# Start of the expert phase reordered: token count, gate weighing, first gather, gate transposes and the down-bias wait, with some renames

A Trainium2 kernel in raw Bass, reviewed for correctness before it was run.

## The reference

~~~python
import jax, jax.numpy as jnp
from jax import lax
import numpy as np
D_MODEL = 1024
BATCH = 1
SEQ = 256
DEPTH = 1
CHUNK = 64
N_MEM = 256
EPS = 1e-6
ROPE_THETA = 10000.0
RET_HEADS = 4
RET_DK = 64
RET_DV = 128
SWA_HEADS = 4
SWA_KV_HEADS = 2
SWA_DH = 64
SWA_WINDOW = 128
SWA_WIN_CHUNKS = SWA_WINDOW // CHUNK
MEM_HEADS = 4
MEM_DH = 64
N_EXPERTS = 32
TOP_K = 4
D_EXPERT = D_MODEL
SWIGLU_LIMIT = 7.0
SWIGLU_ALPHA = 1.702
MOE_BLOCK = 256
RET_QK_W = RET_HEADS * RET_DK
RET_V_W = RET_HEADS * RET_DV
SWA_Q_W = SWA_HEADS * SWA_DH
SWA_KV_W = SWA_KV_HEADS * SWA_DH
MEM_Q_W = MEM_HEADS * MEM_DH
MEM_KV_W = 2 * MEM_HEADS * MEM_DH
MIX_WIDTH = RET_V_W + SWA_Q_W + MEM_Q_W
IN_SPLITS = (RET_QK_W, RET_QK_W, RET_V_W, RET_V_W, SWA_Q_W, SWA_KV_W, SWA_KV_W, MEM_Q_W)
IN_WIDTH = RET_QK_W * 2 + RET_V_W * 2 + SWA_Q_W + SWA_KV_W * 2 + MEM_Q_W
kernel_name = "hybrid_retention_swa_memory_moe_block"
def rms_norm(x, g):
    xf = x.astype(jnp.float32)
    y = xf * lax.rsqrt(jnp.mean(xf * xf, axis=-1, keepdims=True) + EPS)
    return (y * g.astype(jnp.float32)).astype(x.dtype)
def rope_tables(positions, dim):
    inv = ROPE_THETA ** (-jnp.arange(0, dim, 2, dtype=jnp.float32) / dim)
    ang = positions.astype(jnp.float32)[..., None] * inv
    return jnp.cos(ang), jnp.sin(ang)
def apply_rope(x, cos, sin):
    x1, x2 = jnp.split(x.astype(jnp.float32), 2, axis=-1)
    c = cos[:, :, None, :]
    s = sin[:, :, None, :]
    return jnp.concatenate([x1 * c - x2 * s, x2 * c + x1 * s], axis=-1).astype(x.dtype)
def retention(q, k, v, g, positions):
    B, S = q.shape[0], q.shape[1]
    nc = S // CHUNK
    f32 = jnp.float32
    cos, sin = rope_tables(positions, RET_DK)
    q = apply_rope(q, cos, sin).astype(f32)
    k = apply_rope(k, cos, sin).astype(f32) * (RET_DK ** -0.5)
    log_gamma = jnp.log1p(-(2.0 ** (-5.0 - jnp.arange(RET_HEADS, dtype=f32))))
    idx = jnp.arange(CHUNK, dtype=f32)
    intra = jnp.exp(log_gamma[:, None, None] * jnp.abs(idx[:, None] - idx[None, :]))
    q_dec = jnp.exp(log_gamma[:, None] * (idx + 1.0)[None, :]).T
    k_dec = jnp.exp(log_gamma[:, None] * (CHUNK - 1.0 - idx)[None, :]).T
    chunk_dec = jnp.exp(log_gamma * CHUNK)
    qc = q.reshape(B, nc, CHUNK, RET_HEADS, RET_DK)
    kc = k.reshape(B, nc, CHUNK, RET_HEADS, RET_DK)
    vc = v.astype(f32).reshape(B, nc, CHUNK, RET_HEADS, RET_DV)
    scores = jnp.einsum('bnihd,bnjhd->bnhij', qc, kc) * intra
    o_intra = jnp.einsum('bnhij,bnjhe->bnihe', scores, vc)
    kv = jnp.einsum('bnjhd,bnjhe->bnhde', kc * k_dec[None, None, :, :, None], vc)
    def step(state, kv_n):
        return state * chunk_dec[None, :, None, None] + kv_n, state
    _, prev = lax.scan(step, jnp.zeros((B, RET_HEADS, RET_DK, RET_DV), f32), jnp.moveaxis(kv, 1, 0))
    prev = jnp.moveaxis(prev, 0, 1)
    o_inter = jnp.einsum('bnihd,bnhde->bnihe', qc * q_dec[None, None, :, :, None], prev)
    o = (o_intra + o_inter).reshape(B, S, RET_HEADS, RET_DV)
    o = o * lax.rsqrt(jnp.mean(o * o, axis=-1, keepdims=True) + EPS)
    o = jax.nn.silu(g.astype(f32)) * o
    return o.reshape(B, S, RET_V_W).astype(v.dtype)
def sliding_window_attention(q, k, v, q_gain, k_gain, sinks, positions):
    B, S = q.shape[0], q.shape[1]
    nc = S // CHUNK
    grp = SWA_HEADS // SWA_KV_HEADS
    f32 = jnp.float32
    cos, sin = rope_tables(positions, SWA_DH)
    q = apply_rope(rms_norm(q, q_gain), cos, sin)
    k = apply_rope(rms_norm(k, k_gain), cos, sin)
    qc = q.astype(f32).reshape(B, nc, CHUNK, SWA_KV_HEADS, grp, SWA_DH)
    kc = k.astype(f32).reshape(B, nc, CHUNK, SWA_KV_HEADS, SWA_DH)
    vc = v.astype(f32).reshape(B, nc, CHUNK, SWA_KV_HEADS, SWA_DH)
    pad = SWA_WIN_CHUNKS - 1
    pw = ((0, 0), (pad, 0), (0, 0), (0, 0), (0, 0))
    kp = jnp.pad(kc, pw)
    vp = jnp.pad(vc, pw)
    kb = jnp.concatenate([kp[:, w:w + nc] for w in range(SWA_WIN_CHUNKS)], axis=2)
    vb = jnp.concatenate([vp[:, w:w + nc] for w in range(SWA_WIN_CHUNKS)], axis=2)
    logits = jnp.einsum('bnihgd,bnjhd->bnhgij', qc, kb) * (SWA_DH ** -0.5)
    key_chunk = (jnp.arange(nc)[:, None] - pad
                 + (jnp.arange(SWA_WIN_CHUNKS * CHUNK) // CHUNK)[None, :])
    valid = key_chunk >= 0
    logits = jnp.where(valid[None, :, None, None, None, :], logits, -jnp.inf)
    sink = sinks.astype(f32).reshape(SWA_KV_HEADS, grp)[None, None, :, :, None, None]
    m = jnp.maximum(jnp.max(logits, axis=-1, keepdims=True), sink)
    p = jnp.exp(logits - m)
    attn = p / (jnp.sum(p, axis=-1, keepdims=True) + jnp.exp(sink - m))
    o = jnp.einsum('bnhgij,bnjhd->bnihgd', attn, vb)
    return o.reshape(B, S, SWA_Q_W).astype(v.dtype)
def memory_attention(q, mk, mv, q_gain, k_gain):
    B, S = q.shape[0], q.shape[1]
    f32 = jnp.float32
    qn = rms_norm(q, q_gain).astype(f32)
    kn = rms_norm(mk, k_gain).astype(f32)
    logits = jnp.einsum('bshd,bmhd->bhsm', qn, kn) * (MEM_DH ** -0.5)
    attn = jax.nn.softmax(logits, axis=-1)
    o = jnp.einsum('bhsm,bmhd->bshd', attn, mv.astype(f32))
    return o.reshape(B, S, MEM_Q_W).astype(mv.dtype)
def moe_ffn(h, w_router, b_router, w_up, b_up, w_down, b_down):
    B, S, D = h.shape
    T = B * S
    TK = T * TOP_K
    ht = h.reshape(T, D)
    logits = (ht @ w_router + b_router).astype(jnp.float32)
    top_val, top_idx = lax.top_k(logits, TOP_K)
    gates = jax.nn.softmax(top_val, axis=-1)
    flat_e = top_idx.reshape(TK).astype(jnp.int32)
    flat_t = jnp.arange(TK, dtype=jnp.int32) // TOP_K
    flat_g = gates.reshape(TK)
    order = jnp.argsort(flat_e)
    se = flat_e[order]
    counts = jnp.zeros((N_EXPERTS,), jnp.int32).at[flat_e].add(1)
    starts = jnp.cumsum(counts) - counts
    padded = ((counts + MOE_BLOCK - 1) // MOE_BLOCK) * MOE_BLOCK
    pad_ends = jnp.cumsum(padded)
    pad_starts = pad_ends - padded
    dest = pad_starts[se] + (jnp.arange(TK, dtype=jnp.int32) - starts[se])
    n_rows = ((TK + MOE_BLOCK - 1) // MOE_BLOCK) * MOE_BLOCK + N_EXPERTS * MOE_BLOCK
    n_blocks = n_rows // MOE_BLOCK
    row_tok = jnp.full((n_rows,), T, jnp.int32).at[dest].set(flat_t[order])
    row_gate = jnp.zeros((n_rows,), jnp.float32).at[dest].set(flat_g[order])
    block_e = jnp.minimum(
        jnp.searchsorted(pad_ends, jnp.arange(n_blocks, dtype=jnp.int32) * MOE_BLOCK, side='right'),
        N_EXPERTS - 1).astype(jnp.int32)
    h_pad = jnp.concatenate([ht, jnp.zeros((1, D), ht.dtype)], axis=0)
    def expert_block(args):
        e, tok, gate = args
        xb = h_pad[tok]
        hu = xb @ w_up[e] + b_up[e]
        x_glu, x_lin = jnp.split(hu, 2, axis=-1)
        x_glu = jnp.minimum(x_glu, SWIGLU_LIMIT)
        x_lin = jnp.clip(x_lin, -SWIGLU_LIMIT, SWIGLU_LIMIT)
        act = x_glu * jax.nn.sigmoid(SWIGLU_ALPHA * x_glu) * (x_lin + 1.0)
        y = act @ w_down[e] + b_down[e]
        return y * gate[:, None].astype(y.dtype)
    y = lax.map(expert_block, (block_e, row_tok.reshape(n_blocks, MOE_BLOCK),
                               row_gate.reshape(n_blocks, MOE_BLOCK)))
    out = jax.ops.segment_sum(y.reshape(n_rows, D), row_tok, num_segments=T + 1)[:T]
    return out.reshape(B, S, D).astype(h.dtype)
def setup_inputs(seed: int = 0) -> dict:
    key = jax.random.key(seed)
    ks = jax.random.split(key, 24)
    f32 = jnp.float32
    nrm = lambda k, shape, s: jax.random.normal(k, shape, f32) * s
    gain = lambda k, shape: 1.0 + 0.02 * jax.random.normal(k, shape, f32)
    x = jax.random.normal(ks[0], (BATCH, SEQ, D_MODEL), f32)
    mem = jax.random.normal(ks[1], (BATCH, N_MEM, D_MODEL), f32)
    offsets = jax.random.randint(ks[2], (BATCH, 1), 0, 64, dtype=jnp.int32) * CHUNK
    positions = (offsets + jnp.arange(SEQ, dtype=jnp.int32)[None, :]).astype(jnp.int32)
    return {
        "x": x,
        "mem": mem,
        "positions": positions,
        "g_mix": gain(ks[3], (DEPTH, D_MODEL)),
        "g_mem": gain(ks[4], (DEPTH, D_MODEL)),
        "w_in": nrm(ks[5], (DEPTH, D_MODEL, IN_WIDTH), D_MODEL ** -0.5),
        "w_mem_kv": nrm(ks[6], (DEPTH, D_MODEL, MEM_KV_W), D_MODEL ** -0.5),
        "swa_q_gain": gain(ks[7], (DEPTH, SWA_DH)),
        "swa_k_gain": gain(ks[8], (DEPTH, SWA_DH)),
        "swa_sinks": nrm(ks[9], (DEPTH, SWA_HEADS), 0.5),
        "mem_q_gain": gain(ks[10], (DEPTH, MEM_DH)),
        "mem_k_gain": gain(ks[11], (DEPTH, MEM_DH)),
        "w_out": nrm(ks[12], (DEPTH, MIX_WIDTH, D_MODEL), MIX_WIDTH ** -0.5),
        "g_ffn": gain(ks[13], (DEPTH, D_MODEL)),
        "w_router": nrm(ks[14], (DEPTH, D_MODEL, N_EXPERTS), D_MODEL ** -0.5),
        "b_router": nrm(ks[15], (DEPTH, N_EXPERTS), 0.01),
        "w_up": nrm(ks[16], (DEPTH, N_EXPERTS, D_MODEL, 2 * D_EXPERT), D_MODEL ** -0.5),
        "b_up": nrm(ks[17], (DEPTH, N_EXPERTS, 2 * D_EXPERT), 0.01),
        "w_down": nrm(ks[18], (DEPTH, N_EXPERTS, D_EXPERT, D_MODEL), D_EXPERT ** -0.5),
        "b_down": nrm(ks[19], (DEPTH, N_EXPERTS, D_MODEL), 0.01),
    }
def reference(x, mem, positions, g_mix, g_mem, w_in, w_mem_kv, swa_q_gain, swa_k_gain, swa_sinks,
              mem_q_gain, mem_k_gain, w_out, g_ffn, w_router, b_router, w_up, b_up, w_down, b_down):
    B, S = x.shape[0], x.shape[1]
    split_at = []
    acc = 0
    for w in IN_SPLITS[:-1]:
        acc += w
        split_at.append(acc)
    for l in range(DEPTH):
        h = rms_norm(x, g_mix[l])
        proj = h @ w_in[l]
        rq, rk, rv, rg, sq, sk, sv, mq = jnp.split(proj, split_at, axis=-1)
        mkv = rms_norm(mem, g_mem[l]) @ w_mem_kv[l]
        mk, mv = jnp.split(mkv, 2, axis=-1)
        n_mem = mem.shape[1]
        o_ret = retention(rq.reshape(B, S, RET_HEADS, RET_DK), rk.reshape(B, S, RET_HEADS, RET_DK),
                          rv.reshape(B, S, RET_HEADS, RET_DV), rg.reshape(B, S, RET_HEADS, RET_DV),
                          positions)
        o_swa = sliding_window_attention(sq.reshape(B, S, SWA_HEADS, SWA_DH),
                                         sk.reshape(B, S, SWA_KV_HEADS, SWA_DH),
                                         sv.reshape(B, S, SWA_KV_HEADS, SWA_DH),
                                         swa_q_gain[l], swa_k_gain[l], swa_sinks[l], positions)
        o_mem = memory_attention(mq.reshape(B, S, MEM_HEADS, MEM_DH),
                                 mk.reshape(B, n_mem, MEM_HEADS, MEM_DH),
                                 mv.reshape(B, n_mem, MEM_HEADS, MEM_DH),
                                 mem_q_gain[l], mem_k_gain[l])
        x = x + jnp.concatenate([o_ret, o_swa, o_mem], axis=-1) @ w_out[l]
        x = x + moe_ffn(rms_norm(x, g_ffn[l]), w_router[l], b_router[l], w_up[l], b_up[l],
                        w_down[l], b_down[l])
    return x
_drawn_inputs = setup_inputs
def setup_inputs(seed=0):
    import zlib
    import numpy as np
    out = dict(_drawn_inputs(seed))
    spreads = {}
    factors = {'g_mem': 7.977,
     'swa_q_gain': 19.191,
     'swa_k_gain': 27.685,
     'swa_sinks': 8.0,
     'mem_q_gain': 6.196,
     'mem_k_gain': 5.577,
     'b_up': 36.727,
     'b_down': 42.49,
     'g_ffn': 4.505,
     'b_router': 7.242}
    for name, (base, spread) in spreads.items():
        noise = np.random.default_rng([zlib.crc32(name.encode()), seed]).standard_normal(out[name].shape)
        drawn = base * np.exp(spread * noise) if base else spread * noise
        out[name] = __import__('jax').numpy.asarray(drawn.astype(out[name].dtype))
    for name, factor in factors.items():
        out[name] = (out[name] * factor).astype(out[name].dtype)
    return out
~~~

## The kernel before

This version passed the check below.

Parts that the change does not touch are left out, as marked.

~~~python
from contextlib import ExitStack
import numpy as np
import concourse.bass as bass
from concourse import mybir
P = 128
CHUNK = 64
EPS = 1e-6
ROPE_THETA = 10000.0
RET_HEADS, RET_DV = 4, 128
SWA_HEADS, SWA_KV_HEADS = 4, 2
MEM_HEADS = 4
DH = 64
TOP_K = 4
LIMIT = 7.0
ALPHA = 1.702
SCALE = DH ** -0.5
MASKED = -1e30
FAR = 1e9
SLOTS = 64
RING = 8
SLOT_COLS = 4096
F32 = mybir.dt.float32
I32 = mybir.dt.int32
U32 = mybir.dt.uint32
ALU = mybir.AluOpType
ACT = mybir.ActivationFunctionType
AX_X = mybir.AxisListType.X
TWO_PI_HI = 6.28125
TWO_PI_MID = float(np.float32(np.round((2 * np.pi - TWO_PI_HI) * 2.0 ** 20) / 2.0 ** 20))
TWO_PI_LO = float(np.float32(2 * np.pi - TWO_PI_HI - TWO_PI_MID))
ROUND = 12582912.0
PI = float(np.float32(np.pi)) - 2.0 ** -22
CONST_WIDTHS = {"ident": P, "inv": DH // 2, "band": 6, "iota": SLOTS, "before": P, "half": 2, "row": 18, "dist": 3 * P}
CONST_FIRST = P + DH // 2
CONST_AT = {}
CONST_COLS = 0
# ... lines 37 to 39 left out
DIST_AT = CONST_AT["dist"][0]
ROW_WIDTHS = {"swa_q": DH, "swa_k": DH, "mem_q": DH, "mem_k": DH, "sinks": SWA_HEADS, "b_router": 32}
ROW_AT = {}
ROW_COLS = 0
# ... lines 44 to 46 left out
def shape_constants(n_experts):
    c = np.zeros((P, CONST_COLS), np.float32)
    def put(name, a):
        lo, hi = CONST_AT[name]
        c[:a.shape[0], lo:hi] = a
    p = np.arange(P)
    put("ident", np.eye(P))
# ... lines 54 to 69 left out
    put("row", p[:, None] % n_experts - 2.0 * pair[None, :])
    return c
def layer_kernel(nc, x, mem, positions, norm_gains, w_in, w_mem_kv, small_params, w_out, w_router, w_up, b_up,
                 w_down, b_down, constants, out):
    _, S, D = x.shape
    E = w_router.shape[2]
    F = w_down.shape[2]
    TILES = S // P
    KD = D // P
    KF = F // P
    PAIRS = E // 2
    BLOCKS = S // SLOTS
    N = 512
    MQ_BANKS = RV_BANKS = RET_O_BANKS = (2, 7)
    MEMT_BANKS = MIXED_BANKS = (0, 1, 3, 4)
    HEAD_BANKS = (5, 6, 0, 1)
    RET_BANKS = (3, 2, 7, 4)
    H2_BANKS = (2, 7, 5, 6)
    ROUTE_BANKS = (2, 5)
    LAST_BANKS = (0, 1, 2, 3)
    assert (S, D, F, E) == (256, 1024, 1024, P // 4) and mem.shape[1] == S
    MIX_CHUNKS = 8
    UP_CHUNKS = KD
    DOWN_CHUNKS = KF // 2
    PAIR_CHUNKS = UP_CHUNKS + DOWN_CHUNKS
    assert 2 * PAIR_CHUNKS % RING == 0 and PAIRS % 2 == 0
    LAPS = 2 * PAIR_CHUNKS // RING
    MIX_SLOTS = RING - 2
    OUTSIDE_UP, OUTSIDE_DOWN = 0, UP_CHUNKS + 2
    BASE = MIX_CHUNKS - 2
    MIX_LOADS = (2, 2, 1, 1, 1, 1, 0, 0)
    with ExitStack() as ctx:
        def sb(name, shape, dt=F32):
            return ctx.enter_context(nc.sbuf_tensor(name, shape, dt))
        def sem(name):
            return ctx.enter_context(nc.semaphore(name))
        psum = ctx.enter_context(nc.psum_tensor("psum", [P, 8, N], F32))
        ring = sb("ring", [P, MIX_SLOTS, SLOT_COLS])
        xy = sb("xy", [P, TILES, D])
        const = sb("const", [P, DIST_AT])
        ones = sb("ones", [P, P])
        norm_gain = sb("norm_gain", [P, 3 * KD])
# ... lines 112 to 115 left out
        top_i = sb("top_i", [P, TILES, 8], U32)
        count_i = sb("count_i", [1, 1], I32)
        KIB = 256
        WORK_KIB = 88
        work = sb("work", [P, WORK_KIB * KIB])
        at = [0]
        def carve(cols):
            at[0] += cols
            assert at[0] <= WORK_KIB * KIB
            return work[:, at[0] - cols:at[0]]
        xn = carve(8 * KIB).rearrange("p (t d) -> p t d", t=TILES)
        late_start = at[0]
        hT = carve(8 * KIB).rearrange("p (k n) -> p k n", k=KD)
        memT = carve(8 * KIB).rearrange("p (k n) -> p k n", k=KD)
        catT = carve(8 * KIB).rearrange("p (k n) -> p k n", k=KD)
        cat_end = at[0]
        rqk = carve(4 * KIB).rearrange("p (t n) -> p t n", t=TILES)
        rv = carve(4 * KIB).rearrange("p (t n) -> p t n", t=TILES)
        extra_start = at[0]
        rg = carve(4 * KIB).rearrange("p (t n) -> p t n", t=TILES)
        sqk = carve(3 * KIB).rearrange("p (t n) -> p t n", t=TILES)
        sv = carve(1 * KIB).rearrange("p (t n) -> p t n", t=TILES)
        mq = carve(2 * KIB).rearrange("p (t n) -> p t n", t=TILES)
        mk = carve(2 * KIB).rearrange("p (t n) -> p t n", t=TILES)
        mv = carve(2 * KIB).rearrange("p (t n) -> p t n", t=TILES)
        sqT = carve(2 * KIB).rearrange("p (g n) -> p g n", g=2)
        mqT = carve(2 * KIB).rearrange("p (g n) -> p g n", g=2)
        mkT = carve(2 * KIB).rearrange("p (g n) -> p g n", g=2)
        decay = carve(6 * KIB).rearrange("p (h n) -> p h n", h=RET_HEADS)
        swaP = carve(6 * KIB).rearrange("p (h n) -> p h n", h=SWA_HEADS)
        memP = carve(8 * KIB).rearrange("p (h t n) -> p h t n", h=MEM_HEADS, t=TILES)
        tmpA = carve(4 * KIB)
        tmpB = carve(4 * KIB)
        start_cols = rg.rearrange("p t n -> p (t n)")
        norm_rows = start_cols[0:3 * KD, 0:P]
        param_row = start_cols[0:1, P:P + ROW_COLS]
        turns = start_cols[:, 512:512 + 2 * TILES * (DH // 2)].rearrange("p (a t n) -> p a t n", a=2, t=TILES)
# ... lines 153 to 159 left out
        memPT = memT.rearrange("p (h b) n -> p h b n", b=2)
        at[0] = late_start
        glu = carve(4 * KIB)
        lin = carve(4 * KIB)
        XT = carve(4 * KIB).rearrange("p (k s) -> p k s", k=KD)
        act_start = at[0]
        actT = carve(4 * KIB).rearrange("p (k s) -> p k s", k=KF)
        sig = carve(4 * KIB)
        sel = carve(1 * KIB).rearrange("p (t s) -> p t s", t=TILES)
        gated = carve(1 * KIB).rearrange("p (t s) -> p t s", t=TILES)
        place = carve(TILES * (BLOCKS * E + 2)).rearrange("p (t c) -> p t c", t=TILES)
        assert at[0] <= cat_end
        at[0] = cat_end
        Y = carve(4 * KIB)
        back = carve(1 * KIB).rearrange("p (t n) -> p t n", t=TILES)
        whose = carve(KIB // 2)
        bup_rows = carve(2 * KIB)
        gates = carve(TILES * E).rearrange("p (t e) -> p t e", t=TILES)
        assert at[0] <= extra_start
        at[0] = extra_start
        slots = [ring[:, s, :] for s in range(MIX_SLOTS)] + [carve(SLOT_COLS), carve(SLOT_COLS)]
        outside_down = carve(SLOT_COLS)
        outside_up = [work[:, start:start + 2 * F] for start in (late_start, act_start)]
        router = sb("router", [P, TILES * E * (2 + 2 * TOP_K)])
        logits, chosen = (router[:, i * TILES * E:(i + 1) * TILES * E].rearrange("p (t e) -> p t e", t=TILES)
                          for i in range(2))
        hits, hitg = (router[:, i * TILES * E:(i + TOP_K) * TILES * E].rearrange("p (t j e) -> p t j e", t=TILES, j=TOP_K)
                      for i in (2, 2 + TOP_K))
        used = [0]
        def cols(n):
            used[0] += n
            assert used[0] <= small.shape[1]
            return small[:, used[0] - n:used[0]]
        ss_mem, rs_mem = cols(TILES), cols(TILES)
        ss_x, rs_x = cols(TILES), cols(TILES)
        ss_mk, rs_mk = cols(8), cols(8)
        ss_mq, rs_mq = cols(8), cols(8)
        ss_s, rs_s = cols(12), cols(12)
        ss_ret, rs_ret = cols(8), cols(8)
        ss_ffn, rs_ffn = cols(TILES), cols(TILES)
        mem_max, mem_neg, mem_sum, mem_inv = cols(8), cols(8), cols(8), cols(8)
        swa_max, swa_neg, swa_sum, swa_sink, swa_inv = cols(8), cols(8), cols(8), cols(8), cols(8)
        minus_half = cols(16)
        posf = cols(TILES)
        top_v = cols(16).rearrange("p (t j) -> p t j", t=TILES)
        top_x = cols(8).rearrange("p (t j) -> p t j", t=TILES)
        top_neg, top_sum, top_inv = cols(TILES), cols(TILES), cols(TILES)
        top_g = cols(8).rearrange("p (t j) -> p t j", t=TILES)
        count_f = cols(1)
        dist = sb("dist", [P, 3 * P])
        angle = sb("angle", [P, 4, TILES, DH // 2])
        cos2 = sb("cos2", [P, TILES, DH])
        sin2 = sb("sin2", [P, TILES, DH])
        cosr = sb("cosr", [P, TILES, DH])
        sinr = sb("sinr", [P, TILES, DH])
        swa_gain = sb("swa_gain", [P, 6, DH])
        def constant(name, rows=P):
            lo, hi = CONST_AT[name]
            return const[0:rows, lo:hi]
        def parameter(name):
            lo, hi = ROW_AT[name]
            return param[:, lo:hi]
        ident = constant("ident")
        ones_ready = sem("ones_ready")
        const_in, tables_in, x_in, mem_in = (
            sem("const_in"), sem("tables_in"), [sem("x_in0"), sem("x_in1")], [sem("mem_in0"), sem("mem_in1")])
        pos_in, params_in, router_in = sem("pos_in"), sem("params_in"), sem("router_in")
        bup_in, bdown_in, out_written = sem("bup_in"), sem("bdown_in"), sem("out_written")
        outside_up_in, outside_down_in = sem("outside_up_in"), sem("outside_down_in")
        last_half_in = sem("last_half_in")
        landed = [sem(f"landed{i}") for i in range(RING)]
        slot_used = sem("slot_used")
        dve_step, pool_step = sem("dve_step"), sem("pool_step")
        squares = {n: sem(f"squares_{n}") for n in ("mem", "x", "mk", "mq", "swa", "ret", "ffn")}
        sums = {n: sem(f"sums_{n}") for n in ("mk", "mq", "swa", "ret")}
        rstd = {n: sem(f"rstd_{n}") for n in ("mem", "x", "mk", "mq", "swa", "ret", "ffn")}
        params_spread, params_ready = sem("params_spread"), sem("params_ready")
# ... lines 237 to 248 left out
        mem_scored, mem_max_ready, mem_exp, memP_ready = (
            sem("mem_scored"), sem("mem_max_ready"), sem("mem_exp"), sem("memP_ready"))
        swa_scored, swa_max_ready, swa_exp, swaP_ready = (
            sem("swa_scored"), sem("swa_max_ready"), sem("swa_exp"), sem("swaP_ready"))
        ret_scored, retP_ready = sem("ret_scored"), sem("retP_ready")
        memP_turned, memPT_ready = sem("memP_turned"), sem("memPT_ready")
        swaP_turned, swaPT_ready = sem("swaP_turned"), sem("swaPT_ready")
        mem_read, swa_read, ret_read = sem("mem_read"), sem("swa_read"), sem("ret_read")
        cat_mem, cat_swa, ret_gated, ret_turned, cat_ret = (
            sem("cat_mem"), sem("cat_swa"), sem("ret_gated"), sem("ret_turned"), sem("cat_ret"))
        mixed, x2_ready, xn2_ready = sem("mixed"), sem("x2_ready"), sem("xn2_ready")
        h2_turned, h2T_ready, routed, top_ready, top_exp = (
            sem("h2_turned"), sem("h2T_ready"), sem("routed"), sem("top_ready"), sem("top_exp"))
        chosen_ready, gates_ready, placed, count_ready = (
            sem("chosen_ready"), sem("gates_ready"), sem("placed"), sem("count_ready"))
        gates_turned, counted = sem("gates_turned"), sem("counted")
        sel_ready, gated_ready, whose_ready = sem("sel_ready"), sem("gated_ready"), sem("whose_ready")
        biased, gathered, xt_ready = sem("biased"), sem("gathered"), sem("xt_ready")
        glu_ready, lin1_ready, sig_ready, act_ready = sem("glu_ready"), sem("lin1_ready"), sem("sig_ready"), sem("act_ready")
        up_done = sem("up_done")
        up_read = sem("up_read")
        gated_turned, back_ready = sem("gated_turned"), sem("back_ready")
        act_turned, actT_ready = sem("act_turned"), sem("actT_ready")
        down_half, y_ready, combined, y_added = sem("down_half"), sem("y_ready"), sem("combined"), sem("y_added")
        w_mem_sb = ring[:, 0, :].rearrange("p (k n) -> p k n", k=KD)
        w_mq_sb = ring[:, 2, 0:2048].rearrange("p (k n) -> p k n", k=KD)
        mem_sb = ring[:, 2, 2048:4096].rearrange("p (t d) -> p t d", t=TILES)
        GROUP_SLOTS = (3, 4, 5, 1)
        w_group_sb = [ring[:, s, :].rearrange("p (k n) -> p k n", k=KD) for s in GROUP_SLOTS]
        w_out_sb = [ring[:, n, :].rearrange("p (k n) -> p k n", k=KD) for n in range(2)]
        def in_ring(u, j, first=False):
            g = BASE + u * PAIR_CHUNKS + j + (first and j < OUTSIDE_DOWN)
            return (g + 2) % RING, g // RING - 1
        def chunk_landed(eng, h, u, j, first=False):
            s, lap = in_ring(u, j, first)
            eng.wait_ge(landed[s], h * (16 * LAPS) + 16 * (MIX_LOADS[s] + lap + 1))
            return slots[s]
        def chunks_used(q, j):
            return q * PAIR_CHUNKS + (BASE + j)
        block = ctx.enter_context(nc.Block())
        def overflowing(eng):
            eng.wait_ge(count_ready, 1)
            return eng.value_load(count_i[0:1, 0:1], min_val=0, max_val=S) > SLOTS
        def further_blocks(eng, pair):
            with eng.Fori(1, BLOCKS) as b:
# ... lines 294 to 301 left out
        def _(sp):
            sp.dma_start(const[:, 0:CONST_FIRST], constants[:, 0:CONST_FIRST]).then_inc(const_in, 16)
            for t in range(TILES):
                sp.dma_start(xy[:, t], x[0, t * P:(t + 1) * P, :]).then_inc(x_in[t], 16)
# ... lines 306 to 308 left out
            sp.dma_start(w_mem_sb, w_mem_kv[0].rearrange("(k p) n -> p k n", p=P)).then_inc(landed[0], 16)
            sp.dma_start(const[:, CONST_FIRST:], constants[:, CONST_FIRST:DIST_AT]).then_inc(tables_in, 16)
            sp.dma_start(dist[:], constants[:, DIST_AT:]).then_inc(tables_in, 16)
            for n in (3, 0, 1, 2):
# ... lines 313 to 319 left out
            def load(s, p, j):
                if j < UP_CHUNKS:
                    src = w_up[0, bass.ds(2 * p, 2), j * P:(j + 1) * P, :].rearrange("e r n -> r e n")
                    sp.dma_start(slots[s].rearrange("r (e n) -> r e n", e=2), src).then_inc(landed[s], 16)
                    return
                i = j - UP_CHUNKS
                src = w_down[0, bass.ds(2 * p, 2), 2 * i * P:(2 * i + 2) * P, :]
                if i < DOWN_CHUNKS - 1:
                    sp.dma_start(slots[s].rearrange("r (e n) -> r e n", e=2), src.rearrange("e (r k) n -> r e (k n)", k=2)
                                 ).then_inc(landed[s], 16)
                    return
                src = src.rearrange("e (r k) n -> r e k n", k=2)
                dst = slots[s].rearrange("r (e k n) -> r e k n", e=2, k=2)
# ... lines 333 to 401 left out
        def _(act):
# ... lines 403 to 503 left out
            act.wait_ge(y_ready, 2)
            act.dma_start(Y[0:E, :], b_down[0]).then_inc(bdown_in, 16)
            for t in range(TILES):
                act.wait_ge(x2_ready, t + 3)
                nc.scalar.activation(XT.rearrange("p k s -> p (k s)"), xy[:, t], ACT.Square,
                                     accum_out=ss_ffn[:, t:t + 1]).then_inc(squares["ffn"], 1)
                act.wait_ge(rstd["ffn"], t + 1)
                nc.scalar.activation(xn[:, t], xy[:, t], ACT.Copy, scale=rs_ffn[:, t:t + 1]).then_inc(xn2_ready, 1)
                act.wait_ge(top_ready, t + 1)
                nc.scalar.activation(top_g[:, t], top_v[:, t, 0:TOP_K], ACT.Exp, bias=top_neg[:, t:t + 1],
                                     accum_out=top_sum[:, t:t + 1]).then_inc(top_exp, 1)
            act.wait_ge(gates_turned, 1)
            nc.scalar.activation(back[0:E], psum[0:E, 4, 0:256].rearrange("p (t n) -> p t n", t=TILES), ACT.Copy
                                 ).then_inc(back_ready, 1)
            def pair(q, p):
                for i in range(2):
                    act.wait_ge(glu_ready, 2 * q + (i + 1))
                    nc.scalar.activation(sig[:, i * N:(i + 1) * N], glu[:, i * N:(i + 1) * N], ACT.Sigmoid, scale=ALPHA
                                         ).then_inc(sig_ready, 1)
                act.wait_ge(gated_turned, q + 1)
                nc.scalar.activation(back, psum[:, 4, 0:256].rearrange("p (t n) -> p t n", t=TILES), ACT.Copy
# ... lines 525 to 540 left out
        def _(dve):
            V = nc.vector
# ... lines 543 to 651 left out
            def by_chunk(a):
                return a.rearrange("p (c m) -> p c m", m=CHUNK)
            for h in range(SWA_HEADS):
                dve.wait_ge(swa_scored, h + 1)
                step(V.scalar_tensor_tensor(out=by_chunk(swaP[:, h]), in0=by_chunk(psum[:, HEAD_BANKS[h], 0:3 * P]),
                                            scalar=SCALE, in1=constant("band").unsqueeze(2).to_broadcast([P, 6, CHUNK]),
                                            op0=ALU.mult, op1=ALU.add))
                V.tensor_reduce(swa_max[:, 2 * h:2 * h + 1], swaP[:, h, 0:P], AX_X, ALU.max)
# ... lines 660 to 669 left out
            for h in range(SWA_HEADS):
# ... lines 671 to 673 left out
                step(V.reciprocal(swa_inv[:, 2 * h:2 * h + 2], swa_inv[:, 2 * h:2 * h + 2]))
                for t, (lo, hi) in enumerate(((0, P), (P, 3 * P))):
                    V.tensor_scalar(swaP[:, h, lo:hi], swaP[:, h, lo:hi], swa_inv[:, 2 * h + t:2 * h + t + 1], None,
                                    ALU.mult).then_inc(swaP_ready, 1)
            for t in range(TILES):
# ... lines 679 to 698 left out
            def choose(t):
# ... lines 700 to 706 left out
                step(V.tensor_copy(top_x[:, t], top_i[:, t, 0:TOP_K]))
                step(V.tensor_tensor(hits[:, t], constant("iota")[:, 0:E].unsqueeze(1).to_broadcast([P, TOP_K, E]),
                                     top_x[:, t].unsqueeze(2).to_broadcast([P, TOP_K, E]), ALU.is_equal))
                V.tensor_reduce(chosen[:, t], hits[:, t].rearrange("p j e -> p e j"), AX_X, ALU.add
                                ).then_inc(chosen_ready, 1)
            def weigh(t):
                dve.wait_ge(top_exp, t + 1)
                step(V.reciprocal(top_inv[:, t:t + 1], top_sum[:, t:t + 1]))
                step(V.tensor_scalar(top_g[:, t], top_g[:, t], top_inv[:, t:t + 1], None, ALU.mult))
                step(V.tensor_tensor(hitg[:, t], hits[:, t], top_g[:, t].unsqueeze(2).to_broadcast([P, TOP_K, E]),
                                     ALU.mult))
                V.tensor_reduce(gates[:, t], hitg[:, t].rearrange("p j e -> p e j"), AX_X, ALU.add
                                ).then_inc(gates_ready, 1)
            def build_whose(p):
                V.tensor_scalar(whose.rearrange("p (e s) -> p e s", e=2),
                                constant("half").unsqueeze(2).to_broadcast([P, 2, SLOTS]), constant("row")[:, bass.ds(p, 1)], None,
                                ALU.is_equal).then_inc(whose_ready, 1)
            build_whose(0)
# ... lines 725 to 732 left out
            take_h2(3)
            weigh(0)
            V.memset(place[:, :, BLOCKS * E:], -FAR)
            choose(1)
# ... lines 737 to 740 left out
            def build_sel(q):
                for t in range(TILES):
                    for e in range(2):
                        last = V.tensor_scalar(sel[:, t, e * SLOTS:(e + 1) * SLOTS], constant("iota"),
                                               place[:, t, bass.ds(2 * q + e, 1)], None, ALU.is_equal)
                last.then_inc(sel_ready, 1)
            def build_gated(q, p):
                for t in range(TILES):
                    for e in range(2):
                        last = V.tensor_scalar(gated[:, t, e * SLOTS:(e + 1) * SLOTS], constant("iota"),
                                               place[:, t, bass.ds(2 * q + e, 1)], gates[:, t, bass.ds(2 * p + e, 1)],
                                               ALU.is_equal, ALU.mult)
                last.then_inc(gated_ready, 1)
            def take_gathered(q, i):
                dve.wait_ge(gathered, 2 * q + (i + 1))
                turned_gain(XT[:, 4 * i:4 * i + 4], psum[:, 6 + i], 2 * KD, 4 * i, 4, P).then_inc(xt_ready, 1)
            def add_combined(q, c, banks=(6, 7, 6, 7)):
                n, t = c // 2, c % 2
                dve.wait_ge(combined, 4 * q + (c + 1))
                part = xy[:, t, n * N:(n + 1) * N]
                V.tensor_tensor(part, psum[:, banks[c]], part, ALU.add).then_inc(y_added, 1)
            build_sel(0)
            for b in range(1, BLOCKS):
                V.tensor_scalar(place[:, :, b * E:(b + 1) * E], logits, -1.0 - b * SLOTS, None, ALU.add)
            dve.wait_ge(counted, 1)
            step(V.tensor_reduce(count_f, psum[:, 4, 256:256 + E], AX_X, ALU.max))
            V.tensor_copy(count_i[:], count_f[0:1]).then_inc(count_ready, 1)
            weigh(1)
            for i in range(2):
                take_gathered(0, i)
            def lin_times_glu(part):
                V.scalar_tensor_tensor(out=lin[:, part], in0=lin[:, part], scalar=1.0, in1=glu[:, part],
                                       op0=ALU.add, op1=ALU.mult).then_inc(lin1_ready, 1)
            def pair(q, p):
                dve.wait_ge(gathered, 2 * q + 2)
                build_sel(q + 1)
                dve.wait_ge(back_ready, q + 1)
                build_gated(q, p)
                dve.wait_ge(biased, q + 1)
                build_whose(p + 1)
                for c in range(4):
                    add_combined(q, c)
                parts = [slice(i * N, (i + 1) * N) for i in range(2)]
                for i, part in enumerate(parts):
                    dve.wait_ge(up_done, 4 * q + (2 * i + 1))
                    V.tensor_scalar(glu[:, part], psum[:, i], LIMIT, None, ALU.min).then_inc(glu_ready, 1)
                    dve.wait_ge(up_done, 4 * q + (2 * i + 2))
                    V.tensor_scalar(lin[:, part], psum[:, 2 + i], LIMIT, -LIMIT, ALU.min, ALU.max).then_inc(up_read, 1)
                    if i == 0:
                        dve.wait_ge(up_read, 2 * q + 1)
                        lin_times_glu(parts[0])
                dve.wait_ge(lin1_ready, 2 * q + 1)
                dve.wait_ge(sig_ready, 2 * q + 1)
                V.tensor_tensor(sig[:, parts[0]], lin[:, parts[0]], sig[:, parts[0]], ALU.mult).then_inc(act_ready, 1)
                dve.wait_ge(up_read, 2 * q + 2)
                lin_times_glu(parts[1])
                dve.wait_ge(lin1_ready, 2 * q + 2)
                dve.wait_ge(sig_ready, 2 * q + 2)
                V.tensor_tensor(sig[:, parts[1]], lin[:, parts[1]], sig[:, parts[1]], ALU.mult).then_inc(act_ready, 1)
                for i in range(2):
                    take_gathered(q + 1, i)
            with dve.Fori(0, PAIRS) as q:
                pair(q, q)
# ... lines 804 to 811 left out
        def _(pe):
            def turn(dst, src):
                n = src.shape[0]
                return pe.transpose(dst, src, ident[0:n, 0:n])
            pe.wait_ge(const_in, 16)
            pe.wait_ge(ones_ready, 1)
            pe.wait_ge(params_in, 32)
            turn(psum[:, 7, 0:3 * KD], norm_rows).then_inc(params_spread, 1)
            pe.matmul(psum[:, 7, 64:64 + ROW_COLS], ones[0:1, :], param_row, start=True, stop=True
                      ).then_inc(params_spread, 1)
            def turn_rows(src, banks, arrived, done):
                for t in range(TILES):
                    pe.wait_ge(arrived[t], 16)
                    for k in range(KD):
                        c = (k % 2) * 256 + t * P
                        mm = turn(psum[:, banks[k // 2], c:c + P], src[:, t, k * P:(k + 1) * P])
                        if t == TILES - 1 and k % 2 == 1:
                            mm.then_inc(done, 1)
# ... lines 830 to 864 left out
            def turn_heads(src, b, groups, done):
                for g in range(groups):
                    for t in range(TILES):
                        c = g * 256 + t * P
                        mm = turn(psum[:, b, c:c + P], src(t, g))
                mm.then_inc(done, 1)
            pe.wait_ge(mk_ready, 2)
# ... lines 872 to 912 left out
            for h in range(MEM_HEADS):
                pe.wait_ge(memP_ready, 2 * h + 2)
                pe.wait_ge(swa_max_ready, h + 1)
                for b in range(2):
                    for t in range(TILES):
                        c = b * 256 + t * P
                        mm = turn(psum[:, HEAD_BANKS[h], c:c + P], memP[:, h, t, b * P:(b + 1) * P])
                mm.then_inc(memP_turned, 1)
            pe.wait_ge(rg_ready, 2)
# ... lines 922 to 941 left out
            for h in range(SWA_HEADS):
                pe.wait_ge(swaP_ready, 2 * h + 2)
                pe.wait_ge(memPT_ready, h + 1)
                for c in range(3):
                    mm = turn(psum[:, HEAD_BANKS[h], c * P:(c + 1) * P], swaP[:, h, c * P:(c + 1) * P])
                mm.then_inc(swaP_turned, 1)
            for g in range(2):
                pe.wait_ge(swaPT_ready, 2 * g + 2)
                for c, (t, b) in enumerate(((0, 0), (1, 0), (1, 1))):
                    for r in range(2):
                        h = 2 * g + r
                        first = g * 256 + t * P
                        mm = pe.matmul(psum[r * DH:(r + 1) * DH, 4, first:first + P], sv[:, b, g * DH:(g + 1) * DH],
                                       swaPT[:, h, c * P:(c + 1) * P], start=b == 0, stop=b == t)
            mm.then_inc(swa_read, 1)
# ... lines 957 to 966 left out
            def turn_h2(c):
                i, t = c // 2, c % 2
                pe.wait_ge(x2_ready, c + 1)
                for k in range(4):
                    first = (4 * i + k) * P
                    mm = turn(psum[:, H2_BANKS[c], k * P:(k + 1) * P], xy[:, t, first:first + P])
                    if k == 0 and c in (1, 3):
                        mm.then_inc(slot_used, 1)
# ... lines 975 to 986 left out
            for t in range(TILES):
                pe.wait_ge(ret_gated, t + 1)
                for h in range(RET_HEADS):
                    c = t * N + h * P
                    mm = turn(psum[:, 5 + t, h * P:(h + 1) * P], tmpB[:, c:c + P])
                mm.then_inc(ret_turned, 1)
            pe.wait_ge(cat_swa, 1)
# ... lines 994 to 1008 left out
            def bias(p, banks, start=False):
                for n in banks:
                    rows = slice(n * E, (n + 1) * E)
                    mm = pe.matmul(psum[:, n], whose[rows, :], bup_rows[rows, :], start=start, stop=False,
                                   skip_group_check=True)
                return mm
            def gather(q, ks=range(KD)):
                pe.wait_ge(sel_ready, q + 1)
                for k in ks:
                    c = (k % 4) * P
                    for t in range(TILES):
                        mm = pe.matmul(psum[:, 6 + k // 4, c:c + P], xn[:, t, k * P:(k + 1) * P], sel[:, t],
                                       start=t == 0, stop=t == TILES - 1)
                    if k % 4 == 3:
                        mm.then_inc(gathered, 1)
            pe.wait_ge(bup_in, 16 * 4)
            pe.wait_ge(whose_ready, 1)
            bias(0, (0, 1), start=True)
            pe.wait_ge(chosen_ready, 2)
            pe.matmul(psum[:, 5, 64:128], constant("before"), chosen.rearrange("p t e -> p (t e)"), start=True, stop=False)
            pe.matmul(psum[:, 5, 96:128], ones[:], chosen[:, 0], start=False, stop=True).then_inc(placed, 1)
            bias(0, (2, 3), start=True).then_inc(biased, 1)
            pe.matmul(psum[:, 4, 256:256 + E], ones[:], chosen[:, 0], start=True, stop=False)
            pe.matmul(psum[:, 4, 256:256 + E], ones[:], chosen[:, 1], start=False, stop=True).then_inc(counted, 1)
            pe.wait_ge(xn2_ready, 2)
            gather(0, range(KD // 2))
            pe.wait_ge(count_ready, 1)
            for t in range(TILES):
                pe.wait_ge(gates_ready, t + 1)
                mm = turn(psum[0:E, 4, t * P:(t + 1) * P], gates[:, t])
            mm.then_inc(gates_turned, 1)
            pe.wait_ge(bdown_in, 16)
            def combine(q, c, banks=(6, 7, 6, 7)):
                n, t = c // 2, c % 2
                pe.matmul(psum[:, banks[c]], back[:, t], Y[:, n * N:(n + 1) * N], start=True, stop=True
                          ).then_inc(combined, 1)
            def pair(h, expert_h, u, first=False):
                q = h * 2 + u
                p = expert_h * 2 + u
                if not first:
                    pe.wait_ge(up_read, 2 * q)
                order = list(range(UP_CHUNKS))
                if first:
                    order.remove(OUTSIDE_UP)
                    order.insert(UP_CHUNKS - 2, OUTSIDE_UP)
                for i, j in enumerate(order):
                    if i == 0:
                        pe.wait_ge(xt_ready, 2 * q + 1)
                    elif j == UP_CHUNKS // 2:
                        pe.wait_ge(xt_ready, 2 * q + 2)
                    if first and i == 1:
                        gather(0, range(KD // 2, KD))
                    if i == 2 and not first:
                        pe.wait_ge(whose_ready, q + 1)
                        bias(p, range(4)).then_inc(biased, 1)
                    elif i == 4:
                        pe.wait_ge(xt_ready, 2 * q + 2)
                        pe.wait_ge(y_ready, 2 * q + 2)
                        pe.wait_ge(back_ready, q + 1)
                        combine(q, 0)
                        combine(q, 1)
                    elif i == 5:
                        for c in (2, 3):
                            pe.wait_ge(y_added, 4 * q + (c - 1))
                            combine(q, c)
                    if first and j == OUTSIDE_UP:
                        pe.wait_ge(outside_up_in, 16 * 2)
                        weights = outside_up
                    else:
                        slot = chunk_landed(pe, h, u, j, first)
                        weights = [slot[:, e * 2 * F:(e + 1) * 2 * F] for e in range(2)]
                    last = i == UP_CHUNKS - 1
                    for n in (0, 2, 1, 3):
                        for e in range(2):
                            r = e * SLOTS
                            mm = pe.matmul(psum[r:r + SLOTS, n], XT[:, j, r:r + SLOTS], weights[e][:, n * N:(n + 1) * N],
                                           start=i == 0 and not first, stop=last, skip_group_check=True)
                        if last:
                            mm.then_inc(up_done, 1)
                    if not last and not (first and j == OUTSIDE_UP):
                        mm.then_inc(slot_used, 1)
                pe.wait_ge(gated_ready, q + 1)
                turn(psum[:, 4, 0:P], gated[:, 0]).then_inc(slot_used, 1)
                turn(psum[:, 4, P:2 * P], gated[:, 1]).then_inc(gated_turned, 1)
                pe.wait_ge(y_added, 4 * q + 4)
                gather(q + 1)
                for i in range(2):
                    pe.wait_ge(act_ready, 2 * q + (i + 1))
                    for k in range(4):
                        j = 4 * i + k
                        column = 256 * (j // 2) + j % 2
                        mm = turn(psum[:, i, k * P:(k + 1) * P], sig[:, column:column + 255:2])
                    mm.then_inc(act_turned, 1)
                pe.wait_ge(back_ready, q + 2)
                for i in range(DOWN_CHUNKS):
                    if i % 2 == 0:
                        pe.wait_ge(actT_ready, 2 * q + (i // 2 + 1))
                    outside = first and UP_CHUNKS + i == OUTSIDE_DOWN
                    last = i == DOWN_CHUNKS - 1
                    slot = slots[in_ring(u, UP_CHUNKS + i, first)[0]]
                    if outside:
                        pe.wait_ge(outside_down_in, 16)
# ... lines 1111 to 1113 left out
                    else:
                        chunk_landed(pe, h, u, UP_CHUNKS + i, first)
                    weights = [slot[:, e * 2 * F:(e + 1) * 2 * F] for e in range(2)]
                    for k in range(2):
                        if last and k == 1:
                            chunk_landed(pe, h, u, UP_CHUNKS + i, first)
                        for n in range(2):
                            for e in range(2):
# ... lines 1122 to 1144 left out
def kernel(**inputs):
# ... lines 1146 to 1159 left out
    args = [nc.dram_tensor(f"in_{name}", a.shape, mybir.dt.from_np(a.dtype), kind="ExternalInput").ap()
            for name, a in arrays.items()]
    out = nc.dram_tensor("out_0", arrays["x"].shape, F32, kind="ExternalOutput").ap()
    layer_kernel(nc, *args, out)
    result = run_bass_kernel_spmd(nc, [{f"in_{name}": a for name, a in arrays.items()}], core_ids=[0])
    return result.results[0]["out_0"]
~~~

## The change

The change shortens the path from routing to the first expert pair. The tensor engine runs the first half of the gather of the token rows before it runs the count matmuls. It moves the gate transposes and the wait for `b_down` into the first pair, close to where their results are needed. The vector engine weighs the second tile's gates and takes the first gathered half before it reduces the token count, so the first up-projection matmuls can start earlier. The remaining edits rename a start offset, drop an unused argument and split a long line.

~~~diff
--- before.py
+++ after.py
@@ -130,9 +130,9 @@
         catT = carve(8 * KIB).rearrange("p (k n) -> p k n", k=KD)
         cat_end = at[0]
         rqk = carve(4 * KIB).rearrange("p (t n) -> p t n", t=TILES)
         rv = carve(4 * KIB).rearrange("p (t n) -> p t n", t=TILES)
-        extra_start = at[0]
+        shared_start = at[0]
         rg = carve(4 * KIB).rearrange("p (t n) -> p t n", t=TILES)
         sqk = carve(3 * KIB).rearrange("p (t n) -> p t n", t=TILES)
         sv = carve(1 * KIB).rearrange("p (t n) -> p t n", t=TILES)
         mq = carve(2 * KIB).rearrange("p (t n) -> p t n", t=TILES)
@@ -174,10 +174,10 @@
         back = carve(1 * KIB).rearrange("p (t n) -> p t n", t=TILES)
         whose = carve(KIB // 2)
         bup_rows = carve(2 * KIB)
         gates = carve(TILES * E).rearrange("p (t e) -> p t e", t=TILES)
-        assert at[0] <= extra_start
-        at[0] = extra_start
+        assert at[0] <= shared_start
+        at[0] = shared_start
         slots = [ring[:, s, :] for s in range(MIX_SLOTS)] + [carve(SLOT_COLS), carve(SLOT_COLS)]
         outside_down = carve(SLOT_COLS)
         outside_up = [work[:, start:start + 2 * F] for start in (late_start, act_start)]
         router = sb("router", [P, TILES * E * (2 + 2 * TOP_K)])
@@ -212,11 +212,11 @@
         sin2 = sb("sin2", [P, TILES, DH])
         cosr = sb("cosr", [P, TILES, DH])
         sinr = sb("sinr", [P, TILES, DH])
         swa_gain = sb("swa_gain", [P, 6, DH])
-        def constant(name, rows=P):
+        def constant(name):
             lo, hi = CONST_AT[name]
-            return const[0:rows, lo:hi]
+            return const[:, lo:hi]
         def parameter(name):
             lo, hi = ROW_AT[name]
             return param[:, lo:hi]
         ident = constant("ident")
@@ -263,9 +263,10 @@
             sem("chosen_ready"), sem("gates_ready"), sem("placed"), sem("count_ready"))
         gates_turned, counted = sem("gates_turned"), sem("counted")
         sel_ready, gated_ready, whose_ready = sem("sel_ready"), sem("gated_ready"), sem("whose_ready")
         biased, gathered, xt_ready = sem("biased"), sem("gathered"), sem("xt_ready")
-        glu_ready, lin1_ready, sig_ready, act_ready = sem("glu_ready"), sem("lin1_ready"), sem("sig_ready"), sem("act_ready")
+        glu_ready, lin1_ready = sem("glu_ready"), sem("lin1_ready")
+        sig_ready, act_ready = sem("sig_ready"), sem("act_ready")
         up_done = sem("up_done")
         up_read = sem("up_read")
         gated_turned, back_ready = sem("gated_turned"), sem("back_ready")
         act_turned, actT_ready = sem("act_turned"), sem("actT_ready")
@@ -761,14 +762,14 @@
                 V.tensor_tensor(part, psum[:, banks[c]], part, ALU.add).then_inc(y_added, 1)
             build_sel(0)
             for b in range(1, BLOCKS):
                 V.tensor_scalar(place[:, :, b * E:(b + 1) * E], logits, -1.0 - b * SLOTS, None, ALU.add)
+            weigh(1)
+            take_gathered(0, 0)
             dve.wait_ge(counted, 1)
             step(V.tensor_reduce(count_f, psum[:, 4, 256:256 + E], AX_X, ALU.max))
             V.tensor_copy(count_i[:], count_f[0:1]).then_inc(count_ready, 1)
-            weigh(1)
-            for i in range(2):
-                take_gathered(0, i)
+            take_gathered(0, 1)
             def lin_times_glu(part):
                 V.scalar_tensor_tensor(out=lin[:, part], in0=lin[:, part], scalar=1.0, in1=glu[:, part],
                                        op0=ALU.add, op1=ALU.mult).then_inc(lin1_ready, 1)
             def pair(q, p):
@@ -1027,18 +1028,18 @@
             pe.wait_ge(chosen_ready, 2)
             pe.matmul(psum[:, 5, 64:128], constant("before"), chosen.rearrange("p t e -> p (t e)"), start=True, stop=False)
             pe.matmul(psum[:, 5, 96:128], ones[:], chosen[:, 0], start=False, stop=True).then_inc(placed, 1)
             bias(0, (2, 3), start=True).then_inc(biased, 1)
+            pe.wait_ge(xn2_ready, 2)
+            gather(0, range(KD // 2))
             pe.matmul(psum[:, 4, 256:256 + E], ones[:], chosen[:, 0], start=True, stop=False)
             pe.matmul(psum[:, 4, 256:256 + E], ones[:], chosen[:, 1], start=False, stop=True).then_inc(counted, 1)
-            pe.wait_ge(xn2_ready, 2)
-            gather(0, range(KD // 2))
-            pe.wait_ge(count_ready, 1)
-            for t in range(TILES):
-                pe.wait_ge(gates_ready, t + 1)
-                mm = turn(psum[0:E, 4, t * P:(t + 1) * P], gates[:, t])
-            mm.then_inc(gates_turned, 1)
-            pe.wait_ge(bdown_in, 16)
+            def turn_gates():
+                pe.wait_ge(count_ready, 1)
+                pe.wait_ge(gates_ready, TILES)
+                for t in range(TILES):
+                    mm = turn(psum[0:E, 4, t * P:(t + 1) * P], gates[:, t])
+                mm.then_inc(gates_turned, 1)
             def combine(q, c, banks=(6, 7, 6, 7)):
                 n, t = c // 2, c % 2
                 pe.matmul(psum[:, banks[c]], back[:, t], Y[:, n * N:(n + 1) * N], start=True, stop=True
                           ).then_inc(combined, 1)
@@ -1057,15 +1058,18 @@
                     elif j == UP_CHUNKS // 2:
                         pe.wait_ge(xt_ready, 2 * q + 2)
                     if first and i == 1:
                         gather(0, range(KD // 2, KD))
+                        turn_gates()
                     if i == 2 and not first:
                         pe.wait_ge(whose_ready, q + 1)
                         bias(p, range(4)).then_inc(biased, 1)
                     elif i == 4:
                         pe.wait_ge(xt_ready, 2 * q + 2)
                         pe.wait_ge(y_ready, 2 * q + 2)
                         pe.wait_ge(back_ready, q + 1)
+                        if first:
+                            pe.wait_ge(bdown_in, 16)
                         combine(q, 0)
                         combine(q, 1)
                     elif i == 5:
                         for c in (2, 3):
~~~

## The check

The check is the build for the chip, then a run in the instruction-level simulator with its race detector on. The run must end, and the outputs must be finite and agree with the reference within bounds. The ways it can end:

A. it passes
B. a data race: two accesses to the same memory (SBUF, PSUM or DRAM) that nothing orders, a PSUM bank conflict among them
C. a semaphore race: a wait that different increments can meet, or an increment or clear that is not ordered with a wait and can change what the wait sees
D. deadlock or hang: instructions wait on each other for ever, whether the build finds the cycle, the simulator stops, or the run times out
E. NaN or inf turns up in an output or on the way
F. wrong values: finite, but they differ from the reference by more than the check allows
G. a read of memory that was never written or still holds another tile's data, or an access out of bounds
H. the build refuses the kernel: no space, an operand or instruction that the hardware rules do not allow, or a check of the builder such as low-precision accumulation
I. the chip stops the program with an error

## The review, before the run

**Deadlock at the new interleave (highest risk).**
- DVE now runs `build_sel(0)`, `weigh(1)`, `take_gathered(0, 0)`, wait `counted` 1, count, `count_ready`, `take_gathered(0, 1)`.
- PE now runs `gather(0, range(KD // 2))`, the count matmuls, then the first pair.
- `weigh(1)` needs `top_exp` 2. ACT gives it after `top_ready` 2, which `choose(1)` already raised.
- `take_gathered(0, 0)` needs `gathered` 1. PE raises it after `xn2_ready` 2 (ACT) and `sel_ready` 1 (DVE, already issued).
- `counted` 1 follows on PE with no further wait, so DVE reaches `count_ready`.
- In the first pair, `order` is 1,2,3,4,5,6,0,7. Trip i=0 waits for `xt_ready` 1, which is already due.
- Trip i=1 gathers the second half (`gathered` 2), then `turn_gates()` waits for `count_ready` 1 and `gates_ready` 2. DVE has raised or will raise both before it needs `gathered` 2.
- Trip i=3 (j=4) waits for `xt_ready` 2, which `take_gathered(0, 1)` gives.
- Trip i=4 waits for `back_ready` 1. ACT gives it after `gates_turned` 1, raised at i=1. The chain has no cycle.

**PSUM bank 4.**
- The count matmuls write columns 256:288. Bank 4's earlier use in `MIXED_BANKS` ended before `x2_ready` 4, which `turn_h2(3)` waited for.
- DVE reduces those columns after `counted`. PE's gate transposes into the same bank wait for `count_ready`, raised after the reduce.
- ACT reads after `gates_turned`. PE's next write there, the `gated` transpose, waits for `gated_ready`, which DVE raises only after `back_ready`.
- The Trainium skill's PSUM page says any two engines on one bank and quadrant collide even at different columns. These waits order whole accesses, so that is covered.

**Banks 6, 7 and 0 to 3.**
- `take_gathered(0, 0)` reads bank 6 while PE may write bank 4; PE's next writes to banks 0 to 3 and 7 wait for `xt_ready` 1.
- DVE reads bank 7 only after `gathered` 2, while PE uses bank 4 or the up banks.
- `combine(0, ...)` into 6 and 7 waits for `xt_ready` 2.
- Transposing into bank 4 inside the open up groups leaves the `has_written` bits of banks 0 to 3 alone. The second-half gather already sat inside that group.

**XT.**
- ACT uses it as scratch for the squares. DVE's write follows `gathered` 1, which follows `xn2_ready` 2, which follows both squares.
- DVE writes XT[4:8] while PE reads XT[1..3]; these are disjoint.
- `outside_up` covers glu/lin and actT/sig, not XT.

**Y and `bdown_in`.**
- The first reader of `Y` is `combine(0, 0)`. `pe.wait_ge(bdown_in, 16)` now stands directly before it.
- The down matmuls, and so the later rewrite of `Y`, still follow on PE. One wait on the first pair is enough for later trips.

**Earlier `slot_used`.**
- The first increment can now precede the gate work. It frees j=1's chunk, with g=8 and slot 2, which lies in `ring`.
- `gates`, `back`, `whose`, `bup_rows` and `Y` lie below `shared_start`, outside every slot. No load can overtake a gate read.

**Counts.**
- `gates_ready` gets two increments and the wait is `TILES` = 2. DVE raises them in order, so one wait covers both tiles.
- `counted`, `count_ready` and `gates_turned` still get one increment each at this stage. No increment of `gathered` or `xt_ready` is added or lost.

**DVE same-engine hazards.**
- The `place` writes for later blocks are followed by the `step` waits in `weigh(1)` and the count reduce.
- `hits` and `count_f` keep their `step` waits. `build_gated` reads `gates` after the round trip through PE and ACT.

**Numerics and build.**
- The same operations run on the same operands; no accumulation order changes.
- The least trusted place is the dropped `rows` argument together with the rename of `extra_start`. A use in the omitted lines would stop the build. Every visible call is `constant(name)` alone, and the visible uses of the offset are all renamed.
- Next least trusted is `turn_gates()` inside the first pair, closed above.

Chances: A 93%, B 2%, C 0.5%, D 1.5%, E 0.3%, F 1%, G 0.5%, H 1%, I 0.2%.

Forecast: A

## The result

The version passed the check.

## Which parts matter

Each of these was run through the same check:

- the change without its part at lines 267 to 267 (from `glu_ready, lin1_ready, sig_ready, act_ready = sem("glu_ready"), sem("l`) of the kernel before: passed the check
- the change without its part at lines 1061 to 1068 (from `if i == 2 and not first:`) of the kernel before: deadlocked ("DeadlockException: Deadlock detected! / simulate(): machine quiescent with 41 timeline(s) still parked — deadlock: /   core 0 I-101: parked on SemWait { wait: SyncWait { sync_type: semaphore, id: 124, ant_name: Some("slot_used"), wait_mode: sem_ge_imm, wait_value: Some(13), wait_reg: None }, receive_overhead_ns: 0 }")

## Why

**The gate transposes still happen once, early enough.** The old PE code transposed the gates before the first pair. The new code defines `turn_gates()` and calls it at trip i=1 of the first pair, after `gather(0, range(KD // 2, KD))`.

The order in the code is as follows. ACT waits at `act.wait_ge(gates_turned, 1)`, then copies `back` and raises `back_ready`. PE raises `gates_turned` inside `turn_gates()`. Later, at i=4, PE waits at `pe.wait_ge(back_ready, q + 1)` with q=0. The holder (trip i=1) stands before the waiter (trip i=4) in PE's program, so the chain closes.

The run without the part at lines 1061 to 1068 supports this. That part holds both the call to `turn_gates()` and the moved `bdown_in` wait. With the function defined but never called, `gates_turned` stays 0, ACT never raises `back_ready`, and PE stops at i=4 before that trip's `slot_used` increment. The run deadlocked, with an instruction parked on `slot_used` at 13. The code that makes that wait is left out; a loader starved of released slots fits it. The missing `bdown_in` wait cannot cause a deadlock by itself, since it only removes a wait.

**The waits between DVE and PE form no cycle.** On DVE, `weigh(1)` and `take_gathered(0, 0)` now precede `dve.wait_ge(counted, 1)`. On PE, the first-half gather precedes the count matmuls, and neither waits for DVE's count. So `gathered` reaches 1, then `counted` reaches 1, then DVE raises `count_ready`.

`take_gathered(0, 1)` needs `gathered` 2, which PE raises at i=1 before `turn_gates()` waits for `count_ready`. A small slip would close a cycle: if `turn_gates()` stood before the second gather and DVE took both halves before the count, PE would hold `gathered` 2 behind `count_ready` while DVE held `count_ready` behind `gathered` 2 (not run).

**Bank 4 is shared by the count and the gates.** DVE reduces columns `256:256 + E` after `counted`. PE's gate transposes write columns 0 to 255 of the same bank after `pe.wait_ge(count_ready, 1)`, raised after the reduce. ACT reads after `gates_turned`. PE's next write there waits for `gated_ready`, which DVE raises after `dve.wait_ge(back_ready, q + 1)`. Dropping the `count_ready` wait would let PE write the bank DVE reads (not run).

**`b_down` has landed in `Y` before its first reader.** ACT's DMA of `b_down` into `Y[0:E, :]` signals `bdown_in`. The first reader is `combine(0, 0)`, and `pe.wait_ge(bdown_in, 16)` now stands directly before it under `if first:`. Moving the wait past the combine would leave that read unordered against the DMA (not run).

**Banks 6 and 7 and `XT`.** `take_gathered(0, 0)` reads bank 6 after `gathered` 1, and the second gather writes bank 7. The first combines overwrite both banks only after `pe.wait_ge(xt_ready, 2 * q + 2)`. ACT's use of `XT` as scratch ends before `xn2_ready` 2, which PE awaits before gathering.

**Not numerical.** The same operations run on the same operands. The split of the semaphore line is layout only; the run without it passed.

**Not settled.** The runs do not test the `bdown_in` wait apart from the `turn_gates()` call, nor the DVE reorder, nor the moved count matmuls one by one. Those rest on reading the code. The body of `step` is among the lines left out, so the DVE ordering inside `weigh` rests on its use.

## On a chip

No chip run and no timing is shown, so whether the reorder saves time is open. The Trainium skill's PSUM page says that two engines on one bank and quadrant at once raise an error on the chip; the code's waits around bank 4 order the whole accesses, so nothing shown gives cause to expect one there.

## The review in hindsight

The forecast was right. The deciding step was "Trip i=4 waits for `back_ready` 1. ACT gives it after `gates_turned` 1, raised at i=1." The run without that part bears it out: with no call to `turn_gates()`, the machine stops. The review also placed the second gather before the `count_ready` wait, which rules out the cycle between PE and DVE, and it found the first reader of `Y` for the moved `bdown_in` wait. Its claim about the vector engine's same-engine order leans on the `step` waits, whose definition is left out, so that line is support rather than proof.

## What to carry to other kernels

When a producer is moved from straight-line code into a trip of a later loop, list each waiter on its semaphore, through every engine in between, and check that on its own engine the producer's new place stands before every waiter that the chain reaches there. Here the transposes at trip i=1 feed a wait at trip i=4 by way of ACT, and losing the call stopped the machine with a wait on a different semaphore, `slot_used`. The semaphore named in a deadlock message may therefore be the end of the chain and not its cause.
